# Reordering the tail of the output projection and its hand-over to the next projection: PE program order, PSUM release, and issue gates for pre-norm and residual adds

A Trainium2 kernel in Tile, reviewed for correctness before it was run.

## The reference

~~~python
import jax, jax.numpy as jnp
from jax import lax
import numpy as np
D_MODEL = 2048
BATCH = 1
SEQ = 256
DEPTH = 2
HEAD_DIM = 128
Q_BLOCK = 128
GRID_W = 64
ROPE_THETA = 10000.0
NORM_EPS = 1e-6
NEG_INF = -1e30
A_HEADS = 8
DILATED_BRANCHES = ((128, 1), (512, 4), (2048, 16))
B_Q_HEADS = 8
B_KV_HEADS = 2
B_GROUP = B_Q_HEADS // B_KV_HEADS
C_HEADS = 16
C_Q_RANK = 512
C_KV_RANK = 512
C_NOPE_DIM = 128
C_ROPE_DIM = 64
C_V_DIM = 128
D_FF = 5632
CONV_WIDTH = 3
A_QKV_COLS = 3 * A_HEADS * HEAD_DIM
B_Q_COLS = B_Q_HEADS * HEAD_DIM
B_KV_COLS = B_KV_HEADS * HEAD_DIM
IN0_COLS = A_QKV_COLS + B_Q_COLS + 2 * B_KV_COLS
MIX0_WIDTH = (A_HEADS + B_Q_HEADS) * HEAD_DIM
IN1_COLS = C_Q_RANK + C_KV_RANK + C_ROPE_DIM
MIX1_WIDTH = C_HEADS * C_V_DIM
kernel_name = 'hybrid_dilated_gqa_mla_convglu_encoder'
def rms_norm(x, g):
    xf = x.astype(jnp.float32)
    y = xf * lax.rsqrt(jnp.mean(xf * xf, axis=-1, keepdims=True) + NORM_EPS)
    return (y * g.astype(jnp.float32)).astype(x.dtype)
def rope_cos_sin(pos, dim):
    inv = ROPE_THETA ** (-jnp.arange(0, dim, 2, dtype=jnp.float32) / dim)
    ang = pos.astype(jnp.float32)[:, None] * inv[None, :]
    return jnp.cos(ang), jnp.sin(ang)
def apply_rope(x, cos, sin):
    xf = x.astype(jnp.float32)
    half = x.shape[-1] // 2
    x1, x2 = xf[..., :half], xf[..., half:]
    c = cos[None, :, None, :]
    s = sin[None, :, None, :]
    return jnp.concatenate([x1 * c - x2 * s, x2 * c + x1 * s], axis=-1).astype(x.dtype)
def axial_rope(x, row, col):
    half = x.shape[-1] // 2
    xr = apply_rope(x[..., :half], *rope_cos_sin(row, half))
    xc = apply_rope(x[..., half:], *rope_cos_sin(col, half))
    return jnp.concatenate([xr, xc], axis=-1)
def dense_block_attention(q, k, v, scale):
    bsz, seq, hk, grp, dq = q.shape
    dv = v.shape[-1]
    nb = seq // Q_BLOCK
    qb = jnp.swapaxes(q.reshape(bsz, nb, Q_BLOCK, hk, grp, dq), 0, 1)
    def one_block(qi):
        s = jnp.einsum('bqhgd,bkhd->bhgqk', qi, k, preferred_element_type=jnp.float32) * scale
        p = jax.nn.softmax(s, axis=-1)
        return jnp.einsum('bhgqk,bkhd->bqhgd', p.astype(v.dtype), v)
    out = lax.map(one_block, qb)
    return jnp.swapaxes(out, 0, 1).reshape(bsz, seq, hk * grp * dv)
def dilated_attention(q, k, v, scale):
    bsz, seq, heads, hd = q.shape
    nb = seq // Q_BLOCK
    qb = jnp.swapaxes(q.reshape(bsz, nb, Q_BLOCK, heads, hd), 0, 1)
    starts = jnp.arange(nb, dtype=jnp.int32) * Q_BLOCK
    def one_block(args):
        qi, s0 = args
        qpos = s0 + jnp.arange(Q_BLOCK, dtype=jnp.int32)
        outs, lses = [], []
        for (window, dil) in DILATED_BRANCHES:
            reach = window // (2 * dil)
            offs = dil * jnp.arange(-reach, reach + 1, dtype=jnp.int32)
            kpos = qpos[:, None] + offs[None, :]
            valid = (kpos >= 0) & (kpos < seq)
            idx = jnp.clip(kpos, 0, seq - 1)
            kg = k[:, idx]
            vg = v[:, idx]
            s = jnp.einsum('bqhd,bqjhd->bhqj', qi, kg, preferred_element_type=jnp.float32) * scale
            s = jnp.where(valid[None, None], s, NEG_INF)
            m = jnp.max(s, axis=-1, keepdims=True)
            e = jnp.exp(s - m)
            den = jnp.sum(e, axis=-1)
            o = jnp.einsum('bhqj,bqjhd->bqhd', (e / den[..., None]).astype(vg.dtype), vg,
                           preferred_element_type=jnp.float32)
            outs.append(o)
            lses.append(m[..., 0] + jnp.log(den))
        alpha = jax.nn.softmax(jnp.stack(lses, axis=0), axis=0)
        alpha = jnp.transpose(alpha, (0, 1, 3, 2))[..., None]
        return jnp.sum(alpha * jnp.stack(outs, axis=0), axis=0).astype(q.dtype)
    out = lax.map(one_block, (qb, starts))
    return jnp.swapaxes(out, 0, 1).reshape(bsz, seq, heads, hd)
def mixer_dilated_gqa(h, w_in, q_norm, k_norm, w_out, pos, row, col):
    bsz, seq, _ = h.shape
    proj = h @ w_in
    c1 = A_QKV_COLS
    c2 = c1 + B_Q_COLS
    c3 = c2 + B_KV_COLS
    a_qkv = proj[..., :c1].reshape(bsz, seq, 3, A_HEADS, HEAD_DIM)
    b_q = proj[..., c1:c2].reshape(bsz, seq, B_Q_HEADS, HEAD_DIM)
    b_k = proj[..., c2:c3].reshape(bsz, seq, B_KV_HEADS, HEAD_DIM)
    b_v = proj[..., c3:].reshape(bsz, seq, B_KV_HEADS, HEAD_DIM)
    scale = HEAD_DIM ** -0.5
    cos, sin = rope_cos_sin(pos, HEAD_DIM)
    a_q = apply_rope(a_qkv[:, :, 0], cos, sin)
    a_k = apply_rope(a_qkv[:, :, 1], cos, sin)
    o_a = dilated_attention(a_q, a_k, a_qkv[:, :, 2], scale).reshape(bsz, seq, A_HEADS * HEAD_DIM)
    b_q = axial_rope(rms_norm(b_q, q_norm), row, col)
    b_k = axial_rope(rms_norm(b_k, k_norm), row, col)
    b_q = b_q.reshape(bsz, seq, B_KV_HEADS, B_GROUP, HEAD_DIM)
    o_b = dense_block_attention(b_q, b_k, b_v, scale)
    return jnp.concatenate([o_a, o_b], axis=-1) @ w_out
def mixer_mla(h, w_in, q_a_norm, kv_a_norm, w_uq, w_ukv, w_out, pos):
    bsz, seq, _ = h.shape
    c = h @ w_in
    c_q = c[..., :C_Q_RANK]
    c_kv = c[..., C_Q_RANK:C_Q_RANK + C_KV_RANK]
    k_r = c[..., C_Q_RANK + C_KV_RANK:]
    cos, sin = rope_cos_sin(pos, C_ROPE_DIM)
    q = (rms_norm(c_q, q_a_norm) @ w_uq).reshape(bsz, seq, C_HEADS, C_NOPE_DIM + C_ROPE_DIM)
    q = jnp.concatenate([q[..., :C_NOPE_DIM], apply_rope(q[..., C_NOPE_DIM:], cos, sin)], axis=-1)
    kv = (rms_norm(c_kv, kv_a_norm) @ w_ukv).reshape(bsz, seq, C_HEADS, C_NOPE_DIM + C_V_DIM)
    k_nope, v = kv[..., :C_NOPE_DIM], kv[..., C_NOPE_DIM:]
    k_rope = apply_rope(k_r[:, :, None, :], cos, sin)
    k = jnp.concatenate([k_nope, jnp.broadcast_to(k_rope, (bsz, seq, C_HEADS, C_ROPE_DIM))], axis=-1)
    o = dense_block_attention(q[:, :, :, None, :], k, v, (C_NOPE_DIM + C_ROPE_DIM) ** -0.5)
    return o @ w_out
def depthwise_conv3(h, w, b):
    ch = h.shape[-1]
    y = lax.conv_general_dilated(h, w[:, None, :].astype(h.dtype), window_strides=(1,),
                                 padding=((CONV_WIDTH // 2, CONV_WIDTH // 2),),
                                 dimension_numbers=('NWC', 'WIO', 'NWC'),
                                 feature_group_count=ch)
    return y + b.astype(h.dtype)
def conv_glu(h, w_up, conv_w, conv_b, w_down):
    u = h @ w_up
    gate, val = u[..., :D_FF], u[..., D_FF:]
    gate = depthwise_conv3(gate, conv_w, conv_b)
    return (jax.nn.gelu(gate, approximate=False) * val) @ w_down
def setup_inputs(seed: int = 0) -> dict:
    key = jax.random.key(seed)
    ks = jax.random.split(key, 32)
    f32 = jnp.float32
    def w(k, shape, fan_in):
        return jax.random.normal(k, shape, f32) * fan_in ** -0.5
    def gain(k, n):
        return 1.0 + 0.02 * jax.random.normal(k, (n,), f32)
    return {
        'x': jax.random.normal(ks[0], (BATCH, SEQ, D_MODEL), f32),
        'l0_mix_pre': gain(ks[1], D_MODEL),
        'l0_w_in': w(ks[2], (D_MODEL, IN0_COLS), D_MODEL),
        'l0_q_norm': gain(ks[3], HEAD_DIM),
        'l0_k_norm': gain(ks[4], HEAD_DIM),
        'l0_w_out': w(ks[5], (MIX0_WIDTH, D_MODEL), MIX0_WIDTH),
        'l0_mix_post': gain(ks[6], D_MODEL),
        'l0_ffn_pre': gain(ks[7], D_MODEL),
        'l0_w_up': w(ks[8], (D_MODEL, 2 * D_FF), D_MODEL),
        'l0_conv_w': w(ks[9], (CONV_WIDTH, D_FF), CONV_WIDTH),
        'l0_conv_b': 0.02 * jax.random.normal(ks[10], (D_FF,), f32),
        'l0_w_down': w(ks[11], (D_FF, D_MODEL), D_FF),
        'l0_ffn_post': gain(ks[12], D_MODEL),
        'l1_mix_pre': gain(ks[13], D_MODEL),
        'l1_w_in': w(ks[14], (D_MODEL, IN1_COLS), D_MODEL),
        'l1_q_a_norm': gain(ks[15], C_Q_RANK),
        'l1_kv_a_norm': gain(ks[16], C_KV_RANK),
        'l1_w_uq': w(ks[17], (C_Q_RANK, C_HEADS * (C_NOPE_DIM + C_ROPE_DIM)), C_Q_RANK),
        'l1_w_ukv': w(ks[18], (C_KV_RANK, C_HEADS * (C_NOPE_DIM + C_V_DIM)), C_KV_RANK),
        'l1_w_out': w(ks[19], (MIX1_WIDTH, D_MODEL), MIX1_WIDTH),
        'l1_mix_post': gain(ks[20], D_MODEL),
        'l1_ffn_pre': gain(ks[21], D_MODEL),
        'l1_w_up': w(ks[22], (D_MODEL, 2 * D_FF), D_MODEL),
        'l1_conv_w': w(ks[23], (CONV_WIDTH, D_FF), CONV_WIDTH),
        'l1_conv_b': 0.02 * jax.random.normal(ks[24], (D_FF,), f32),
        'l1_w_down': w(ks[25], (D_FF, D_MODEL), D_FF),
        'l1_ffn_post': gain(ks[26], D_MODEL),
    }
def reference(x,
              l0_mix_pre, l0_w_in, l0_q_norm, l0_k_norm, l0_w_out, l0_mix_post,
              l0_ffn_pre, l0_w_up, l0_conv_w, l0_conv_b, l0_w_down, l0_ffn_post,
              l1_mix_pre, l1_w_in, l1_q_a_norm, l1_kv_a_norm, l1_w_uq, l1_w_ukv, l1_w_out,
              l1_mix_post, l1_ffn_pre, l1_w_up, l1_conv_w, l1_conv_b, l1_w_down, l1_ffn_post):
    bsz, seq, _ = x.shape
    rows = seq // GRID_W
    pos = jnp.arange(seq, dtype=jnp.int32)
    row = jnp.repeat(jnp.arange(rows, dtype=jnp.int32), GRID_W)
    col = jnp.tile(jnp.arange(GRID_W, dtype=jnp.int32), rows)
    layers = (
        dict(mix_pre=l0_mix_pre, mixer=(l0_w_in, l0_q_norm, l0_k_norm, l0_w_out), mix_post=l0_mix_post,
             ffn_pre=l0_ffn_pre, ffn=(l0_w_up, l0_conv_w, l0_conv_b, l0_w_down), ffn_post=l0_ffn_post),
        dict(mix_pre=l1_mix_pre, mixer=(l1_w_in, l1_q_a_norm, l1_kv_a_norm, l1_w_uq, l1_w_ukv, l1_w_out),
             mix_post=l1_mix_post, ffn_pre=l1_ffn_pre, ffn=(l1_w_up, l1_conv_w, l1_conv_b, l1_w_down),
             ffn_post=l1_ffn_post),
    )
    for i in range(DEPTH):
        p = layers[i]
        h = rms_norm(x, p['mix_pre'])
        if i % 2 == 0:
            m = mixer_dilated_gqa(h, *p['mixer'], pos, row, col)
        else:
            m = mixer_mla(h, *p['mixer'], pos)
        x = x + rms_norm(m, p['mix_post'])
        h = rms_norm(x, p['ffn_pre'])
        x = x + rms_norm(conv_glu(h, *p['ffn']), p['ffn_post'])
    return x
_drawn_inputs = setup_inputs
def setup_inputs(seed=0):
    import zlib
    import numpy as np
    out = dict(_drawn_inputs(seed))
    spreads = {}
    factors = {'l0_q_norm': 5.985,
     'l0_k_norm': 5.957,
     'l0_mix_post': 2.918,
     'l0_ffn_pre': 3.306,
     'l0_conv_b': 4.57,
     'l0_ffn_post': 4.868,
     'l1_mix_pre': 4.84,
     'l1_q_a_norm': 8.0,
     'l1_kv_a_norm': 5.088,
     'l1_mix_post': 18.488,
     'l1_ffn_pre': 13.273,
     'l1_conv_b': 19.311,
     'l1_ffn_post': 29.014}
    for name, (base, spread) in spreads.items():
        noise = np.random.default_rng([zlib.crc32(name.encode()), seed]).standard_normal(out[name].shape)
        drawn = base * np.exp(spread * noise) if base else spread * noise
        out[name] = __import__('jax').numpy.asarray(drawn.astype(out[name].dtype))
    for name, factor in factors.items():
        out[name] = (out[name] * factor).astype(out[name].dtype)
    return out
~~~

## The kernel before

This version passed the check below.

Parts that the change does not touch are left out, as marked.

~~~python
from collections import deque
from contextlib import ExitStack
import numpy as np
import concourse.bass as bass
import concourse.tile as tile
from concourse import mybir
F32 = mybir.dt.float32
F32R = mybir.dt.float32r
BF16 = mybir.dt.bfloat16
AF = mybir.ActivationFunctionType
ALU = mybir.AluOpType
AX = mybir.AxisListType
P = 128
T = 256
D = 2048
KD = D // P
DFF = 5632
KF = DFF // P
NFG = DFF // 512
HD = 128
EPS = 1e-6
NEG = -1e30
HOLD = 3
LAGS = 3, 2, 1
G_NAMES = ["l0_mix_pre", "l0_ffn_pre", "l1_mix_pre", "l1_ffn_pre",
           "l0_conv_w", "l0_conv_b", "l1_conv_w", "l1_conv_b"]
G_COLS = [16] * 4 + [3 * KF, KF] * 2
G_AT = {n: sum(G_COLS[:i]) for i, n in enumerate(G_NAMES)}
G_ALL = sum(G_COLS)
class Model:
    def __init__(self, ctx, tc, a, out):
        self.tc, self.nc, self.a, self.out = tc, tc.nc, a, out
        self.soon, self.bg, self.running = [], deque(), []
        self.held = deque()
        self.gate, self.lead, self.led = (), None, 8
        self.second = None
        pool = lambda name, **k: ctx.enter_context(tc.tile_pool(name=name, **k))
# ... lines 38 to 52 left out
    def tick(self, width=4):
        for item in list(self.soon):
            if self.ready(item[1]) and next(item[0], StopIteration) is StopIteration:
                self.soon.remove(item)
        while self.bg and len(self.running) < width and self.ready(self.bg[0][1]):
            self.running.append(self.bg.popleft()[0])
        for g in list(self.running):
# ... lines 60 to 72 left out
    def _load(self, i):
        if i >= len(self.chunks) or i in self.loaded or i < self.at or i in self.made:
            return
        raw = self.wp.tile([P, 1024], F32, tag="raw", name="raw", bufs=4)
        self.nc.sync.dma_start(out=raw, in_=self.chunks[i])
        self.loaded[i] = raw
    def _split(self, i, parts=1):
# ... lines 80 to 83 left out
        hi = self.wp.tile([P, 1024], F32R, tag="whi", name="whi", bufs=3)
        lo = self.wp.tile([P, 1024], F32R, tag="wlo", name="wlo", bufs=3)
        n = 1024 // parts
        with self.behind(self.gate):
            for j in range(parts):
                s = slice(n * j, n * j + n)
                self.nc.scalar.copy(hi[:, s], raw[:, s])
                self.nc.vector.tensor_tensor(out=lo[:, s], in0=raw[:, s], in1=hi[:, s].bitcast(F32),
                                             op=ALU.subtract)
        self.made[i] = (hi, lo)
    def behind(self, instructions):
        stack = ExitStack()
        for ins in instructions:
            stack.enter_context(self.tc.issue_after(ins.ins))
        return stack
    def weights(self, upto=None):
        i = self.at
        if upto is None:
            upto = i + (2 if self.lead else 3)
            self.follow()
        for j in range(i, upto):
            self._split(j)
        for j in range(upto, i + 6):
            self._load(j) if j < upto + 4 else None
        self.at += 1
        return self.made.pop(i)
    def follow(self):
        if self.lead and not next(self.lead, False):
            self.lead, self.gate = None, ()
    def psum(self, tag, dtype=F32):
        return self.ps.tile([P, 512], dtype, tag=tag, name="ps", bufs=4)
    def warm(self, n):
        ps = self.psum("acc")
        for _ in range(n):
            self.tc.keep_in_program_order(
                self.nc.tensor.matmul(ps[:, :T], self.zeros[:, :P], self.zeros, start=True, stop=True))
    def acc(self, n):
        while self.held and sum(k for _, k in self.held) + n > 4:
            self.finish(self.held.popleft()[0])
        return [self.psum("acc") for _ in range(n)]
    def evac(self, gen, n, after=()):
        self.now(gen, after)
        self.held.append((gen, n))
        return gen
    def mm3(self, ps, lh, ll, rh, rl, start, stop):
        mm = self.nc.tensor.matmul
        mm(ps, lh, rh, start=start, stop=False)
        mm(ps, lh, rl, start=False, stop=False)
        mm(ps, ll, rh, start=False, stop=stop)
    def proj_t(self, nk, x, tag):
        mm = self.nc.tensor.matmul
        out = [self.psum(tag) for _ in range(4)]
        for c in range(nk // 2):
            halves = self.by_halves()
            if halves:
                hi, lo = self.weights(self.at + 1)
                both = lambda a: a.rearrange("p (a t) -> p a t", a=2)
                for ts in halves:
                    for i in range(4):
                        for k in range(2):
                            s = slice(k * 512 + i * P, k * 512 + (i + 1) * P)
                            mm(both(out[i])[:, :, ts], hi[:, s], both(x(k))[:, :, ts],
                               start=k == 0 and ts.start == 0, stop=False)
                            mm(out[i][:, ts], lo[:, s], x(k)[:, ts], start=False, stop=False)
                self.tick()
                continue
            hi, lo = self.weights()
            for i in range(4):
                for kk in range(2):
                    k = 2 * c + kk
                    s = slice(kk * 512 + i * P, kk * 512 + (i + 1) * P)
                    mm(out[i], hi[:, s], x(k), start=k == 0, stop=False)
                    mm(out[i][:, :T], lo[:, s], x(k)[:, :T], start=False, stop=k == nk - 1)
            self.tick()
        return out
    def by_halves(self):
        second, self.second = self.second, None
        if second is None:
            return None
        def halves():
            yield slice(0, P)
            second()
            yield slice(P, T)
        return halves()
    def proj_tok(self, nk, x, order=None, before={}, hold=0):
        out = self.acc(2)
        order = order or list(range(nk))
        n = nk // 2
        def chunk(c, t, w):
            ts = slice(t * P, (t + 1) * P)
            for kk in range(2):
                k = 2 * c + kk
                s = slice(kk * 512, (kk + 1) * 512)
                xh, xl = x(order[k])
                self.mm3(out[t], xh[:, ts], xl[:, ts], w[0][:, s], w[1][:, s], k == 0, k == nk - 1)
        for c in range(n - hold):
            if c in before:
                before[c]()
            halves = self.by_halves()
            w = self.weights(self.at + 1 if halves else None)
            for t, _ in enumerate(halves or range(2)):
                chunk(c, t, w)
            self.tick()
        if hold:
            last = self.at + hold
            ws = [self.weights(last) for _ in range(hold)]
            for t in range(2):
                for c in range(n - hold, n):
                    chunk(c, t, ws[c - n + hold])
        return out
    def proj_small(self, x, n, nk):
        ps, = self.acc(1)
        v = ps[:, :2 * n].rearrange("p (t n) -> p t n", t=2)
        hi, lo = self.weights()
        for t in range(2):
            for k in range(nk):
                s = slice(k * n, (k + 1) * n)
                xh, xl = x(k)
                ts = slice(t * P, (t + 1) * P)
                self.mm3(v[:, t, :], xh[:, ts], xl[:, ts], hi[:, s], lo[:, s], k == 0, k == nk - 1)
        self.tick()
        return v
    def proj_pair(self, x):
        ps, = self.acc(1)
        v = ps.rearrange("p (i t) -> p i t", i=2)
        hi, lo = self.weights()
        for i in range(2):
            for k in range(4):
                s = slice(k * 256 + i * P, k * 256 + (i + 1) * P)
                xh, xl = x(k)
                self.mm3(v[:, i, :], hi[:, s], lo[:, s], xh, xl, k == 0, k == 3)
        self.tick()
        return v
    def turn(self, out, x):
        self.tc.keep_in_program_order(self.nc.tensor.transpose(out, x, self.ident_r))
    def turn_whole(self, out, x):
        self.tc.keep_in_program_order(self.nc.tensor.transpose(out, x, self.ident))
    def joined(self, sp, out, ps):
        b = sp.tile([P, T], F32, tag="half", name="half", bufs=2)
        self.nc.scalar.copy(b, ps[:, T:])
        self.nc.vector.tensor_tensor(out=out, in0=ps[:, :T], in1=b, op=ALU.add)
        return out
    def col(self, tag, n=1, bufs=2):
        return self.small.tile([P, n], F32, tag=tag, name=tag, bufs=bufs)
    def heron(self, s, v, r):
        nc = self.nc
        nc.vector.tensor_tensor(out=r, in0=s, in1=s, op=ALU.mult)
        nc.vector.tensor_tensor(out=r, in0=r, in1=v, op=ALU.add)
        nc.vector.reciprocal(out=r, in_=r)
        nc.vector.scalar_tensor_tensor(out=r, in0=s, scalar=2.0, in1=r, op0=ALU.mult, op1=ALU.mult)
    def rstd_over(self, ss, r, n, dim):
        nc = self.nc
        r2, v, s = self.col("r2", 2), self.col("v8", 8), self.col("s8", 8)
        v, s = (a[:, :2 * n].rearrange("p (t n) -> p t n", t=2) for a in (v, s))
        out = self.small.tile([P, 2, n], F32, tag=f"rr{n}", name="rr", bufs=4)
        nc.vector.scalar_tensor_tensor(out=r2, in0=r, scalar=1.0 / dim, in1=r, op0=ALU.mult, op1=ALU.mult)
        for t in range(2):
            nc.vector.tensor_scalar(out=v[:, t, :], in0=ss[:, t, :], scalar1=r2[:, t:t + 1], scalar2=EPS,
                                    op0=ALU.mult, op1=ALU.add)
        nc.scalar.activation(s, v, AF.Sqrt)
        self.heron(s, v, out)
        for t in range(2):
            nc.vector.tensor_scalar(out=out[:, t, :], in0=out[:, t, :], scalar1=r[:, t:t + 1], scalar2=None,
                                    op0=ALU.mult)
        return out
    def square_sums(self, acc, x):
        junk = self.small.tile([P, 512], BF16, tag="junk", name="junk", bufs=1)
        self.nc.scalar.activation(junk[:, :x.shape[-1]], x, AF.Square, accum_out=acc)
    def table(self, f, x):
        self.nc.scalar.activation(self.spare, x, f)
    def pre_norm(self, sp=None):
        nc = self.nc
        yield
        ss = self.small.tile([P, 2, 4], F32, tag="ss", name="ss", bufs=2)
        for c in range(4):
            while self.led <= 2 * c:
                yield
            for t in range(2):
                self.square_sums(ss[:, t, c:c + 1], self.x[c][:, t, :])
            yield
        tot, v, s = self.col("tot", 2), self.col("prev", 2), self.col("pres", 2)
        self.r = self.col("prer", 2)
        nc.vector.tensor_reduce(out=tot, in_=ss, op=ALU.add, axis=AX.X)
        nc.vector.tensor_scalar(out=v, in0=tot, scalar1=1.0 / D, scalar2=EPS, op0=ALU.mult, op1=ALU.add)
        nc.scalar.activation(s, v, AF.Sqrt)
        self.heron(s, v, self.r)
        yield
        if sp is not None:
            pb = self.psum("at")
            for t in range(2):
                nc.tensor.matmul(pb[:, t * P:(t + 1) * P], self.r[:, t:t + 1].broadcast_to([P, P]), self.ident,
                                 start=True, stop=True)
            self.rb = sp.tile([P, T], F32, tag="rb", name="rb", bufs=1)
            nc.vector.tensor_copy(self.rb, pb[:, :T])
    def gain(self, name, i=0):
        c = G_AT[name] + i
        return self.g[:, c:c + 1]
    def split(self, k, src, pre, ts=slice(0, T)):
        nc = self.nc
        c, j = divmod(k, 4)
        if self.xhl[c] is None:
            self.xhl[c] = self.act.tile([P, 4, 2, T], F32R, tag=f"xm{c}", name=f"xhl{c}")
        xh, xl = self.xhl[c][:, j, 0, ts], self.xhl[c][:, j, 1, ts]
        return self.parted_by(xh, xl, src, self.gain(pre, k))
    def x_parts(self):
        x = self.xhl
        return lambda k: (x[k // 4][:, k % 4, 0, :], x[k // 4][:, k % 4, 1, :])
    def out_proj(self, nk, parts, post, pre, order=None, before={}):
        nc = self.nc
        ss = self.small.tile([P, 2, 4], F32, tag="ss", name="ss", bufs=2)
        m, gains = [], []
        def gain_row(c):
            gb = self.small.tile([P, 512], F32, tag="gb", name="gb", bufs=2)
            nc.sync.dma_start(out=gb, in_=self.a["post"][post:post + 1, 512 * c:512 * c + 512].broadcast_to([P, 512]))
            gains.append(gb)
        def scaled(c, t):
            nc.vector.tensor_tensor(out=m[c][:, t, :], in0=ps[t], in1=gains[c], op=ALU.mult)
        gain_row(0)
        for c in range(3):
            gain_row(c + 1)
            ps = self.proj_tok(nk, parts, order, before if c == 0 else {})
            m.append(self.act.tile([P, 2, 512], F32, tag=f"xm{c + 1}", name=f"m{c}"))
            for t in range(2):
                self.square_sums(ss[:, t, c:c + 1], ps[t])
                scaled(c, t)
            if c == 1:
                self.table(AF.Sqrt, ss[:, 0, 1:2])
        part = self.col("part", 2)
        nc.vector.tensor_reduce(out=part, in_=ss[:, :, 0:3], op=ALU.add, axis=AX.X)
        nc.vector.tensor_scalar(out=part, in0=part, scalar1=1.0 / D, scalar2=EPS, op0=ALU.mult, op1=ALU.add)
        ps = self.proj_tok(nk, parts, order, hold=HOLD)
        m.append(self.small.tile([P, 2, 512], F32, tag="m3", name="m3", bufs=1))
        r = []
        def factor(t):
            cols = self.col("post", 4)
            acc, s, v, u = (cols[:, n:n + 1] for n in range(4))
            r.append(self.col("postr"))
            self.square_sums(acc, ps[t])
            nc.scalar.activation(s, acc, AF.Sqrt, scale=1.0 / D, bias=part[:, t:t + 1])
            nc.vector.tensor_scalar(out=v, in0=acc, scalar1=1.0 / D, scalar2=part[:, t:t + 1],
                                    op0=ALU.mult, op1=ALU.add)
            nc.vector.scalar_tensor_tensor(out=u, in0=s, scalar=s, in1=v, op0=ALU.mult, op1=ALU.add)
            nc.vector.reciprocal(out=u, in_=u)
            return nc.vector.tensor_scalar(out=r[t], in0=s, scalar1=2.0, scalar2=u, op0=ALU.mult, op1=ALU.mult)
        def add(c, t, s):
            x = self.x[c][:, t, s]
            return nc.vector.scalar_tensor_tensor(out=x, in0=m[c][:, t, s], scalar=r[t], in1=x,
                                                  op0=ALU.mult, op1=ALU.add)
        full = slice(0, 512)
        factor(0)
        if pre is None:
            scaled(3, 0)
            for t in range(2):
                if t:
                    factor(1)
                    scaled(3, 1)
                for c in range(4):
                    add(c, t, full)
                    nc.sync.dma_start(out=self.out[:, t, 512 * c:512 * c + 512], in_=self.x[c][:, t, :])
            return
        tp = [None] * 8
        def turns(p, t):
            if t == 0:
                tp[p] = self.psum("at").rearrange("p (i t) -> p i t", i=2)
            for i in range(2):
                k = 2 * p + i
                nc.tensor.transpose(tp[p][:, i, t * P:(t + 1) * P],
                                    self.x[k // 4][:, t, (k % 4) * P:(k % 4 + 1) * P], self.ident)
        self.xhl = [None] * 4
        self.led = 0
        def half(t):
            turns(0, t)
            ts = slice(t * P, (t + 1) * P)
            for i in range(2):
                gate = self.split(i, tp[0][:, i, ts], pre, ts)
            return gate
        add(0, 0, full)
        self._split(self.at)
        half(0)
        turns(1, 0)
        add(1, 0, full)
        turns(2, 0)
        turns(3, 0)
        add(2, 0, full)
        factor(1)
        def pair(p):
            c, h = divmod(p, 2)
            if c and h == 0:
                if c == 3:
                    scaled(3, 0)
                    scaled(3, 1)
                    add(c, 0, full)
                add(c, 1, full)
            if p > 3:
                turns(p, 0)
            turns(p, 1)
            for i in range(2):
                self.split(2 * p + i, tp[p][:, i, :], pre)
        def second():
            self.last = add(0, 1, slice(0, 256))
            with self.behind([self.last]):
                self.gate = half(1)
                add(0, 1, slice(256, 512))
            self.led, self.lead = 1, rest()
        def rest():
            for p in range(1, 8):
                with self.behind([self.last]):
                    pair(p)
                self.led = p + 1
                yield True
        self.second = second
    def attend(self, scores, sc, mask, v, v_gen, put, sp):
        nc, use = self.nc, self.use
        while use["p"] >= self.p_bufs:
            yield
        use["p"] += 1
        num = isinstance(sc, float)
        ps = self.psum("at").rearrange("p (i k) -> p i k", i=2)
        for i in range(2):
            pairs = scores(i)
            for n, (l, r) in enumerate(pairs):
                self.tc.keep_in_program_order(
                    nc.tensor.matmul(ps[:, i, :], l, r, start=n == 0, stop=n == len(pairs) - 1))
        nm, den = self.col("nm", 2, 3), self.col("den", 2, 3)
        p = sp.tile([P, 2, T], F32, tag="p", name="p", bufs=self.p_bufs)
        if mask is not None:
            for i in range(2):
                nc.vector.scalar_tensor_tensor(out=p[:, i, :], in0=ps[:, i, :], scalar=sc[:, i:i + 1],
                                               in1=mask[:, i, :], op0=ALU.mult, op1=ALU.add)
            nc.vector.tensor_reduce(out=nm, in_=p, op=ALU.max, axis=AX.X, negate=True)
        else:
            nc.vector.tensor_reduce(out=nm, in_=ps, op=ALU.max, axis=AX.X, negate=True)
            if num:
                nc.vector.tensor_scalar(out=nm, in0=nm, scalar1=sc, scalar2=None, op0=ALU.mult)
            else:
                nc.vector.tensor_tensor(out=nm, in0=nm, in1=sc, op=ALU.mult)
        for i in range(2):
            mul = 1.0 if mask is not None else sc if num else sc[:, i:i + 1]
            nc.scalar.activation(p[:, i, :], (ps if mask is None else p)[:, i, :], AF.Exp, bias=nm[:, i:i + 1],
                                 scale=mul, accum_out=den[:, i:i + 1])
        nc.vector.reciprocal(out=den, in_=den)
# ... lines 425 to 432 left out
        pT = sp.tile([P, 2, 2, T], F32R, tag="pT", name="pT", bufs=2)
# ... lines 434 to 444 left out
        for j in range(2):
            vh, vl = v(j)
            self.mm3(po, vh, vl, pT[:, 0, j, :], pT[:, 1, j, :], j == 0, j == 1)
        use["pT"] -= 1
        h, l = put
        nc.scalar.copy(h, po)
        nc.vector.tensor_tensor(out=l, in0=po, in1=h.bitcast(F32), op=ALU.subtract)
    def parted(self, hi, lo, x):
        self.nc.scalar.copy(hi, x)
        self.nc.vector.tensor_tensor(out=lo, in0=x, in1=hi.bitcast(F32), op=ALU.subtract)
    def parted_by(self, hi, lo, x, r):
        h = self.nc.scalar.activation(hi, x, AF.Copy, scale=r)
        return h, self.nc.vector.scalar_tensor_tensor(out=lo, in0=x, scalar=r, in1=hi.bitcast(F32),
                                                      op0=ALU.mult, op1=ALU.subtract)
    def mixed(self, sp):
        oh = [sp.tile([P, 4, T], F32R, name=f"oh{i}") for i in range(4)]
        ol = [sp.tile([P, 4, T], F32R, name=f"ol{i}") for i in range(4)]
        return lambda h: (oh[h // 4][:, h % 4, :], ol[h // 4][:, h % 4, :])
    def turned(self, sp, ps, n, block, tab, put, scale=None):
        nc = self.nc
        whole = []
        for t in range(2):
            x = ps[t][:, :n * P]
            y = sp.tile([P, 512], F32, tag="y", name="y", bufs=4)[:, :n * P]
            z = sp.tile([P, 512], F32, tag="z", name="z", bufs=1)[:, :n * P]
            heads = lambda a: a.rearrange("p (h f) -> p h f", f=P)
            blocks = lambda a: a.rearrange("p (h n s b) -> p h n s b", n=P // block // 2, s=2, b=block)
            sin = tab[:, t, 1].rearrange("p o (n s b) -> p o n s b", s=2, b=block)
            def times(out, a, b):
                if scale is not None and scale.__code__.co_argcount == 1:
                    nc.vector.scalar_tensor_tensor(out=out, in0=a, scalar=scale(t), in1=b,
                                                   op0=ALU.mult, op1=ALU.mult)
                else:
                    nc.vector.tensor_tensor(out=out, in0=a, in1=b, op=ALU.mult)
            times(heads(y), heads(x), tab[:, t, 0].broadcast_to([P, n, P]))
            for a in range(2):
                times(blocks(z)[:, :, :, a, :], blocks(x)[:, :, :, 1 - a, :],
                      sin[:, :, :, a, :].broadcast_to([P, n, P // block // 2, block]))
            nc.vector.tensor_tensor(out=y, in0=y, in1=z, op=ALU.add)
            if scale is not None and scale.__code__.co_argcount == 2:
                for i in range(n):
                    s = slice(i * P, (i + 1) * P)
                    nc.vector.tensor_scalar(out=y[:, s], in0=y[:, s], scalar1=scale(t, i), scalar2=None,
                                            op0=ALU.mult)
# ... lines 489 to 501 left out
    def first_x(self, sp):
        xt = []
        def load(p):
            xt.append(sp.tile([P, 2, T], F32, tag=f"k{p % 4}", name="xt", bufs=1))
# ... lines 506 to 521 left out
    def mixer0(self, pre):
        nc, tc, a = self.nc, self.tc, self.a
        with tc.tile_pool(name="mix0", bufs=1) as sp:
            self.first_x(sp)
            self.ident = self.const.tile([P, P], F32, name="ident")
            nc.scalar.dma_start(out=self.ident, in_=a["ident"])
            self.ident_r = self.const.tile([P, P], F32R, name="ident_r")
            x = self.x_parts()
# ... lines 530 to 532 left out
            table = lambda tag, name: sp.tile([P, 2, 2, 1, P], F32, tag=tag, name=name, bufs=1)
            tabA, tabB = [], [table("tab0", "tabB0"), table("tab1", "tabB1")]
            vB = sp.tile([P, 2, 2, 256], F32R, name="vB")
            kB = sp.tile([P, 2, 2, T], F32R, name="kB")
            def first_loads():
                for _ in range(5):
                    yield
                for c in range(4):
                    self.x[c] = self.act.tile([P, 2, 512], F32, name=f"x{c}")
                    nc.sync.dma_start(out=self.x[c], in_=a["x"][c])
                    if c == 1:
                        raw = table("tab2", "tabraw")
                        nc.sync.dma_start(out=raw, in_=a["ropeB"])
                        z = sp.tile([P, 512], F32, tag="z", name="z", bufs=1)
                        g = z[:, :256].rearrange("p (i o f) -> p i o f", i=2, o=1)
                        nc.sync.dma_start(out=g, in_=a["qk"].broadcast_to([P, 2, 1, P]))
                    yield
                turn = lambda v: v.rearrange("p t (n s b) -> p t n s b", s=2, b=32)
                for i in range(2):
                    nc.vector.tensor_tensor(out=tabB[i][:, :, 0, 0, :], in0=raw[:, :, 0, 0, :],
# ... lines 553 to 560 left out
                nc.sync.dma_start(out=tabA[0], in_=a["ropeA"])
                nc.scalar.copy(self.ident_r, self.ident)
            loads = self.now(first_loads())
            norm = self.now(self.pre_norm(), (loads,))
            def head_rstd(ps, n, factor, put):
                ss = self.small.tile([P, 2, n], F32, tag=f"hs{n}", name="hs", bufs=2)
                for t in range(2):
                    for i in range(n):
                        self.square_sums(ss[:, t, i:i + 1], ps[t][:, i * P:(i + 1) * P])
                yield
                rr = self.rstd_over(ss, self.r, n, HD)
                if factor != 1.0:
                    nc.vector.tensor_scalar(out=rr, in0=rr, scalar1=factor, scalar2=None, op0=ALU.mult)
                put.append(rr)
            def evac_kvB(ps):
# ... lines 576 to 578 left out
                yield from head_rstd(ps, 2, 1.0, got)
                yield from self.turned(sp, ps, 2, 32, tabB[1], lambda i: kB[:, i],
                                       lambda t, i: got[0][:, t, i:i + 1])
            def q_tiles():
                return [sp.tile([P, 2, T], F32R, tag=f"q{i}", name=f"q{i}", bufs=2) for i in range(4)]
            def evac_qB(ps, q, sc):
                yield from head_rstd(ps, 4, scale, sc)
                q += q_tiles()
                yield from self.turned(sp, ps, 4, 32, tabB[0], lambda i: q[i])
            def scores(q, k):
                def pairs(i):
                    bs = slice(i * P, (i + 1) * P)
                    return [(q[:, 0, bs], k[:, 0, :]), (q[:, 0, bs], k[:, 1, :]), (q[:, 1, bs], k[:, 0, :])]
                return pairs
            def headB(h, q, sc):
                kv = h // 4
                s = slice(kv * P, (kv + 1) * P)
                yield from self.attend(scores(q[h % 4], kB[:, kv]), sc[0][:, :, h % 4], None,
                                       lambda j: (vB[:, 0, j, s], vB[:, 1, j, s]), [kvB], o(8 + h), sp)
            def headA(h, q, k, v, v_gen, sc, mask):
                i = h % 4
                s = slice(i * P, (i + 1) * P)
                yield from self.attend(scores(q[i], k[i]), sc, mask[0], lambda j: (v[0][:, 0, j, s], v[0][:, 1, j, s]),
                                       v_gen, o(h), sp)
            kvB = self.evac(evac_kvB(self.proj_tok(KD, x)), 2, (norm,))
# ... lines 604 to 610 left out
            def evac_qA(ps, q, gi):
                if gi == 0:
                    mask.append(sp.tile([P, 2, T], F32, tag="tab1", name="mask", bufs=1))
                    nc.sync.dma_start(out=mask[0], in_=a["mask"])
                    nc.vector.tensor_scalar(out=scA, in0=self.r, scalar1=scale, scalar2=None, op0=ALU.mult)
                q += q_tiles()
                yield from self.turned(sp, ps, 4, 64, tabA[0], lambda i: q[i])
            def evac_kA(ps, k):
                k += [sp.tile([P, 2, T], F32R, tag=f"k{i}", name=f"k{i}", bufs=1) for i in range(4)]
                yield from self.turned(sp, ps, 4, 64, tabA[0], lambda i: k[i], lambda t: self.r[:, t:t + 1])
            def evac_vA(ps, v):
                v.append(sp.tile([P, 2, 2, 512], F32R, tag="v", name="v", bufs=1))
# ... lines 623 to 634 left out
    def mixer1(self, pre):
        nc, tc, a = self.nc, self.tc, self.a
        with tc.tile_pool(name="mix1", bufs=1) as sp:
# ... lines 638 to 641 left out
            tab = sp.tile([P, 2, 2, 1, 64], F32, name="tabC")
            nc.sync.dma_start(out=tab, in_=a["ropeC"])
            cq = sp.tile([P, 4, 2, T], F32R, name="cq")
            ckv = sp.tile([P, 4, 2, T], F32R, name="ckv")
            kr = sp.tile([P, 2, T], F32R, name="kr")
            nc.vector.memset(kr[64:, 1, :].bitcast(F32), 0.0)
            def latent(ps, row, out):
                g = sp.tile([P, 512], F32, tag="grow", name="grow", bufs=1)
                nc.sync.dma_start(out=g, in_=a["lat"][row:row + 1, :].broadcast_to([P, 512]))
                ss = self.small.tile([P, 2, 1], F32, tag="ls", name="ls", bufs=2)
                for t in range(2):
                    self.square_sums(ss[:, t, :], ps[t])
                rr = self.rstd_over(ss, self.r, 1, 512)
                whole = []
                for t in range(2):
                    y = sp.tile([P, 512], F32, tag="y", name="y", bufs=2)
# ... lines 658 to 667 left out
            def rope(y, z, v, n):
                nc.vector.tensor_tensor(out=y, in0=v, in1=tab[:, :, 0].broadcast_to([P, 2, n, 64]), op=ALU.mult)
                for h in range(2):
                    d, f = slice(32 * h, 32 * h + 32), slice(32 - 32 * h, 64 - 32 * h)
                    nc.vector.tensor_tensor(out=z[:, :, :, d], in0=v[:, :, :, f],
                                            in1=tab[:, :, 1, :, d].broadcast_to([P, 2, n, 32]), op=ALU.mult)
                nc.vector.tensor_tensor(out=y, in0=y, in1=z, op=ALU.add)
            def room(tag, n):
                t = sp.tile([P, 512], F32, tag=tag, name=tag, bufs=2 if tag == "y" else 1)
                return t[:, :2 * n * 64].rearrange("p (t h f) -> p t h f", t=2, f=64)
            def proj_kr():
                ps, = self.acc(1)
                hi, lo = self.weights()
                for k in range(KD):
                    s = slice(k * 64, (k + 1) * 64)
                    xhl = xs[k // 4][:, k % 4].rearrange("p a t -> p (a t)")
                    nc.tensor.matmul(ps[:64], hi[:, s], xhl, start=k == 0, stop=False)
                    nc.tensor.matmul(ps[:64, :T], lo[:, s], xhl[:, :T], start=False, stop=k == KD - 1)
                self.tick()
                return ps
            def evac_kr(ps):
                k, y, z = (room(tag, 1) for tag in ("grow", "y", "z"))
                raw = sp.tile([P, 512], F32, tag="p", name="raw", bufs=self.p_bufs)[:64]
                nc.scalar.copy(raw[:, T:], ps[:64, T:])
                nc.vector.tensor_tensor(out=raw[:, :T], in0=ps[:64, :T], in1=raw[:, T:], op=ALU.add)
                yield
                v = self.psum("at")[:, :2 * 64].rearrange("p (t f) -> p t f", t=2)
                for t in range(2):
                    nc.tensor.transpose(v[:, t, :], raw[:, t * P:(t + 1) * P], self.ident[:64, :64])
                hl = sp.tile([P, 2, 512], F32R, tag="hl", name="hl", bufs=2)
                tok = hl[:, 0, :].rearrange("p (t a b f) -> p t a b f", t=2, a=2, b=2)
# ... lines 699 to 710 left out
            def evac_qr(v, qr):
                v = v.rearrange("p t (h f) -> p t h f", f=64)
                y, z = room("y", 4), room("z", 4)
                tok = sp.tile([P, 2, 512], F32R, tag="hl", name="hl", bufs=2).rearrange(
# ... lines 715 to 718 left out
                qr.append(sp.tile([P, 4, T], F32R, tag="qr", name="qr", bufs=2))
# ... lines 720 to 729 left out
            evkr = self.evac(evac_kr(proj_kr()), 1, (evkv,))
            part = lambda c: (lambda k: (c[:, k, 0, :], c[:, k, 1, :]))
            heads = []
            for p in range(8):
# ... lines 734 to 737 left out
                def evac_qk(w, src, qk=qk, p=p):
                    if not qk:
                        qk.append(self.act.tile([P, 2, 2, 2, T], F32R, tag=f"xm{p % 4}", name="qk"))
                    self.parted(qk[0][:, src, :, 0, :], qk[0][:, src, :, 1, :], w)
                    yield
                def evac_v(w, v=v):
                    v.append(sp.tile([P, 2, 2, 256], F32R, tag="v", name="v", bufs=3))
# ... lines 745 to 750 left out
                def head(h, qk=qk, v=v, qr=qr, v_gen=v_gen):
                    i = h % 2
                    def scores(b):
                        bs = slice(b * P, (b + 1) * P)
                        qt, kt = qk[0][:, 0, i], qk[0][:, 1, i]
                        return [(qt[:, 0, bs], kt[:, 0, :]), (qt[:, 0, bs], kt[:, 1, :]), (qt[:, 1, bs], kt[:, 0, :]),
                                (qr[0][:, h % 4, bs], kr[:, 0, :]), (qr[0][:, h % 4, bs], kr[:, 1, :])]
                    s = slice(i * P, (i + 1) * P)
                    yield from self.attend(scores, scale, None, lambda j: (v[0][:, 0, j, s], v[0][:, 1, j, s]),
                                           v_gen, o(h), sp)
                new = [self.later(head(h), (evkr, evqr, eq, ek)) for h in (2 * p, 2 * p + 1)]
# ... lines 762 to 764 left out
    def ffn(self, layer, pre):
        nc, tc = self.nc, self.tc
        with tc.tile_pool(name=f"ffn{layer}", bufs=1) as sp:
            xs = self.xhl
            x = lambda k: xs[k // 4][:, k % 4].rearrange("p a t -> p (a t)")
            gh = [sp.tile([P, 4, T], F32R, name=f"gh{i}") for i in range(NFG)]
            gl = [sp.tile([P, 4, T], F32R, name=f"gl{i}") for i in range(NFG)]
            cw = lambda j, c: self.gain(f"l{layer}_conv_w", j * KF + c)
            norm = self.now(self.pre_norm(sp))
            for gi in range(NFG):
# ... lines 775 to 777 left out
                for i in range(4):
                    c = 4 * gi + i
                    g = self.joined(sp, sp.tile([P, T], F32, tag="g", name="g", bufs=2), pg[i])
                    y = sp.tile([P, T], F32, tag="yf", name="yf", bufs=4)
                    nc.vector.tensor_tensor(out=g, in0=g, in1=self.rb, op=ALU.mult)
                    nc.scalar.activation(y, g, AF.Identity, scale=cw(1, c), bias=self.gain(f"l{layer}_conv_b", c))
                    nc.vector.scalar_tensor_tensor(out=y[:, 1:], in0=g[:, :T - 1], scalar=cw(0, c), in1=y[:, 1:],
                                                   op0=ALU.mult, op1=ALU.add)
                    nc.vector.scalar_tensor_tensor(out=y[:, :T - 1], in0=g[:, 1:], scalar=cw(2, c),
                                                   in1=y[:, :T - 1], op0=ALU.mult, op1=ALU.add)
                    nc.scalar.activation(y, y, AF.Gelu)
                    act.append(y)
                pv = self.proj_t(KD, x, "at")
                for i in range(4):
                    u = self.joined(sp, sp.tile([P, T], F32, tag="u", name="u", bufs=2), pv[i])
                    nc.vector.tensor_tensor(out=u, in0=u, in1=self.rb, op=ALU.mult)
                    nc.vector.tensor_tensor(out=u, in0=u, in1=act[i], op=ALU.mult)
                    self.parted(gh[gi][:, i, :], gl[gi][:, i, :], u)
            g = lambda k: (gh[k // 4][:, k % 4, :], gl[k // 4][:, k % 4, :])
            return self.out_proj(KF, g, 2 * layer + 1, pre)
    def run(self):
# ... lines 799 to 801 left out
        self.g = self.const.tile([P, G_ALL], F32, name="gains")
        nc.scalar.dma_start(out=self.g, in_=a["gains"])
        one = self.small.tile([P, 2], F32, name="one", bufs=1)
# ... lines 805 to 807 left out
        self.zeros = self.const.tile([P, T], BF16, name="zeros")
# ... lines 809 to 815 left out
    def all_chunks(self):
        a = self.a
        groups = lambda w, gs: [w[g, c] for g in gs for c in range(w.shape[1])]
        out = groups(a["w_in0"], [8, 6, 7, 0, 2, 4, 1, 3, 5])
        out += [a["w_out0"][g, c] for g in range(4) for c in (4, 5, 6, 7, 0, 1, 2, 3)]
# ... lines 821 to 850 left out
def kernel(**inp):
# ... lines 852 to 875 left out
    aps = {k[3:]: nc.dram_tensor(k, v.shape, mybir.dt.from_np(v.dtype), kind="ExternalInput").ap()
           for k, v in arr.items()}
    out = nc.dram_tensor("out_x", (2, P, D), F32, kind="ExternalOutput").ap().rearrange("t p f -> p t f")
# ... lines 879 to 883 left out
~~~

## The change

The change shortens the stretch between the last output-projection matmul and the first matmuls of the following layer part. It pins the first chunk's matmuls and the first transposes to program order on TensorE and starts the next pair of input columns in the middle of the second token half. It empties the last two projection banks before the second factor is computed. Residual adds, splits and pre-norm square sums that are not urgent are queued behind the split that the second half waits for.

~~~diff
--- before.py
+++ after.py
@@ -124,13 +124,14 @@
     def evac(self, gen, n, after=()):
         self.now(gen, after)
         self.held.append((gen, n))
         return gen
-    def mm3(self, ps, lh, ll, rh, rl, start, stop):
+    def mm3(self, ps, lh, ll, rh, rl, start, stop, kept=False):
         mm = self.nc.tensor.matmul
-        mm(ps, lh, rh, start=start, stop=False)
-        mm(ps, lh, rl, start=False, stop=False)
-        mm(ps, ll, rh, start=False, stop=stop)
+        keep = self.tc.keep_in_program_order if kept else lambda ins: None
+        keep(mm(ps, lh, rh, start=start, stop=False))
+        keep(mm(ps, lh, rl, start=False, stop=False))
+        keep(mm(ps, ll, rh, start=False, stop=stop))
     def proj_t(self, nk, x, tag):
         mm = self.nc.tensor.matmul
         out = [self.psum(tag) for _ in range(4)]
         for c in range(nk // 2):
@@ -141,11 +142,15 @@
                 for ts in halves:
                     for i in range(4):
                         for k in range(2):
                             s = slice(k * 512 + i * P, k * 512 + (i + 1) * P)
-                            mm(both(out[i])[:, :, ts], hi[:, s], both(x(k))[:, :, ts],
-                               start=k == 0 and ts.start == 0, stop=False)
-                            mm(out[i][:, ts], lo[:, s], x(k)[:, ts], start=False, stop=False)
+                            self.tc.keep_in_program_order(
+                                mm(both(out[i])[:, :, ts], hi[:, s], both(x(k))[:, :, ts],
+                                   start=k == 0 and ts.start == 0, stop=False))
+                            self.tc.keep_in_program_order(
+                                mm(out[i][:, ts], lo[:, s], x(k)[:, ts], start=False, stop=False))
+                        if ts.start and i == 0:
+                            self.follow()
                 self.tick()
                 continue
             hi, lo = self.weights()
             for i in range(4):
@@ -168,22 +173,24 @@
     def proj_tok(self, nk, x, order=None, before={}, hold=0):
         out = self.acc(2)
         order = order or list(range(nk))
         n = nk // 2
-        def chunk(c, t, w):
+        def chunk(c, t, w, kept=False):
             ts = slice(t * P, (t + 1) * P)
             for kk in range(2):
                 k = 2 * c + kk
                 s = slice(kk * 512, (kk + 1) * 512)
                 xh, xl = x(order[k])
-                self.mm3(out[t], xh[:, ts], xl[:, ts], w[0][:, s], w[1][:, s], k == 0, k == nk - 1)
+                self.mm3(out[t], xh[:, ts], xl[:, ts], w[0][:, s], w[1][:, s], k == 0, k == nk - 1, kept)
+                if kept and t == 1 and kk == 0:
+                    self.follow()
         for c in range(n - hold):
             if c in before:
                 before[c]()
             halves = self.by_halves()
             w = self.weights(self.at + 1 if halves else None)
             for t, _ in enumerate(halves or range(2)):
-                chunk(c, t, w)
+                chunk(c, t, w, bool(halves))
             self.tick()
         if hold:
             last = self.at + hold
             ws = [self.weights(last) for _ in range(hold)]
@@ -257,10 +264,11 @@
         ss = self.small.tile([P, 2, 4], F32, tag="ss", name="ss", bufs=2)
         for c in range(4):
             while self.led <= 2 * c:
                 yield
-            for t in range(2):
-                self.square_sums(ss[:, t, c:c + 1], self.x[c][:, t, :])
+            with self.behind(self.gate):
+                for t in range(2):
+                    self.square_sums(ss[:, t, c:c + 1], self.x[c][:, t, :])
             yield
         tot, v, s = self.col("tot", 2), self.col("prev", 2), self.col("pres", 2)
         self.r = self.col("prer", 2)
         nc.vector.tensor_reduce(out=tot, in_=ss, op=ALU.add, axis=AX.X)
@@ -346,10 +354,12 @@
             if t == 0:
                 tp[p] = self.psum("at").rearrange("p (i t) -> p i t", i=2)
             for i in range(2):
                 k = 2 * p + i
-                nc.tensor.transpose(tp[p][:, i, t * P:(t + 1) * P],
-                                    self.x[k // 4][:, t, (k % 4) * P:(k % 4 + 1) * P], self.ident)
+                ins = nc.tensor.transpose(tp[p][:, i, t * P:(t + 1) * P],
+                                          self.x[k // 4][:, t, (k % 4) * P:(k % 4 + 1) * P], self.ident)
+                if p < 2:
+                    self.tc.keep_in_program_order(ins)
         self.xhl = [None] * 4
         self.led = 0
         def half(t):
             turns(0, t)
@@ -358,37 +368,34 @@
                 gate = self.split(i, tp[0][:, i, ts], pre, ts)
             return gate
         add(0, 0, full)
         self._split(self.at)
-        half(0)
+        with self.behind(half(0)):
+            add(1, 0, full)
+        scaled(3, 0)
         turns(1, 0)
-        add(1, 0, full)
-        turns(2, 0)
-        turns(3, 0)
-        add(2, 0, full)
+        scaled(3, 1)
         factor(1)
         def pair(p):
             c, h = divmod(p, 2)
             if c and h == 0:
-                if c == 3:
-                    scaled(3, 0)
-                    scaled(3, 1)
+                if c > 1:
                     add(c, 0, full)
                 add(c, 1, full)
-            if p > 3:
+            if p > 1:
                 turns(p, 0)
             turns(p, 1)
             for i in range(2):
                 self.split(2 * p + i, tp[p][:, i, :], pre)
         def second():
-            self.last = add(0, 1, slice(0, 256))
-            with self.behind([self.last]):
+            last = add(0, 1, slice(0, 256))
+            with self.behind([last]):
                 self.gate = half(1)
                 add(0, 1, slice(256, 512))
             self.led, self.lead = 1, rest()
         def rest():
             for p in range(1, 8):
-                with self.behind([self.last]):
+                with self.behind(self.gate):
                     pair(p)
                 self.led = p + 1
                 yield True
         self.second = second
~~~

## The check

The check is the build for the chip, then a run in the instruction-level simulator with its race detector on. The run must end, and the outputs must be finite and agree with the reference within bounds. The ways it can end:

A. it passes
B. a data race: two accesses to the same memory (SBUF, PSUM or DRAM) that nothing orders, a PSUM bank conflict among them
C. a semaphore race: a wait that different increments can meet, or an increment or clear that is not ordered with a wait and can change what the wait sees
D. deadlock or hang: instructions wait on each other for ever, whether the build finds the cycle, the simulator stops, or the run times out
E. NaN or inf turns up in an output or on the way
F. wrong values: finite, but they differ from the reference by more than the check allows
G. a read of memory that was never written or still holds another tile's data, or an access out of bounds
H. the build refuses the kernel: no space, an operand or instruction that the hardware rules do not allow, or a check of the builder such as low-precision accumulation
I. the chip stops the program with an error

## The review, before the run

The riskiest part is pinning PE order. A pinned instruction must not wait for a slot whose release lies behind a later pinned PE instruction.

**PSUM "acc" (4 banks).** The four projections of `out_proj` each take two tiles, so the last `ps` holds two banks. The FFN's `proj_t` then takes four, so `out[2]` and `out[3]` need that last `ps` released. Under the old order the release came in `pair(6)`, behind `turns` on PE. With pinned first-half matmuls that could have closed a cycle. The change moves `scaled(3, 0)` and `scaled(3, 1)` ahead, beside `factor(1)`. Every reader of `ps` is now traced before the first pinned matmul and depends on no later PE work. The MLA path takes only `self.acc(2)`.

**PSUM "at" (4 banks).** `tp[0]` and `tp[1]` are opened early. From `p > 1` on, `turns(p, 0)` and `turns(p, 1)` sit together in `pair(p)`, followed by the splits that read them. At most two tiles wait on later code, against four before. Earlier tenants, attention tiles or the last `pv`, have all their readers traced by then.

**Pinned order.** The sequence is `turns(0,0)`, `turns(1,0)`, first-half matmuls, `turns(0,1)`, second-half matmuls of `out[0]` (or `kk == 0`), `turns(1,1)`, the rest. `turns(0,1)` needs `add(0, 1, slice(0, 256))`, hence `factor(1)`. `turns(1,1)` needs `add(0, 1, slice(256, 512))`, traced in `second()`. Neither depends on a later PE instruction.

**Coverage of adds.** (0,0) and (1,0) are in the opening. (0,1) is in `second`, in two pieces. (1,1) is in `pair(2)`, (2,0) and (2,1) in `pair(4)`, (3,0) and (3,1) in `pair(6)`. Each runs once and before the transposes that read it. `if c > 1` matches the removal of `add(2, 0, full)` from the opening.

**Tags xm1 to xm3.** `xhl[1]` replaces `m[0]` at `pair(2)`, `xhl[2]` replaces `m[1]` at `pair(4)`, and `xhl[3]` replaces `m[2]` at `pair(6)`. The last add from each `m` is traced earlier in every case. `m3` has one buffer and is written earlier now. Its previous tenant's last reader belongs to the previous `out_proj`.

**Count of `follow`.** `rest` yields seven times. The extra call in chunk 0 traces `pair(1)`, chunks 1 to 6 trace pairs 2 to 7, and chunk 7 exhausts the generator and clears `gate`. Chunk c needs pair c, which is always traced. The gate is empty before the next `out_proj`.

**`led`.** Square sums of `x[c]` wait while `self.led <= 2 * c`. Thresholds 1, 3, 5 and 7 match `second`, `pair(2)`, `pair(4)` and `pair(6)`, so no stale `x` is read.

**Gates.** `half` returns the pair from `parted_by`, an ACT and a DVE instruction, already used that way by `_split`. `behind(self.gate)` adds edges from later instructions to earlier ones only. No `yield` lies inside a `with`. `half(0)` is evaluated before its context opens.

**Written bits.** The first-half matmul with `start` clears the bank's bits. Second-half columns are then overwritten at first touch and accumulated afterwards. This is the accumulation scheme in the Trainium skill's "PSUM — Partial Sum Buffer". The order of matmuls per bank is unchanged and now pinned.

**ACT and DVE on one bank.** `square_sums` and `scaled` both read `ps[t]`, as in the earlier loop over `c`. Tile's tracking orders them.

**Python.** `bool(halves)` does not consume the generator. `mm3` without `kept` calls a harmless lambda. No visible code still reads `self.last`.

**Numerics.** Same operands, same accumulation order, same formulas.

The place deserving least trust is the pinned first-half matmuls on `out[2]` and `out[3]`, since they alone depend on the moved `scaled` calls for bank release. The trace closes this. What remains is the hidden code, such as another user of `self.last` or an unexpected pinned instruction.

A 0.90, B 0.015, C 0.005, D 0.04, E 0.005, F 0.01, G 0.01, H 0.01, I 0.005

Forecast: A

## The result

The version passed the check.

## An earlier try

An earlier version of this change deadlocked:

~~~text
DeadlockException: Deadlock detected!
Tile gb_7999 (needed by I-8000, InstDMACopy from kernel.py::306) is waiting for a slot of tag 'gb' (without tag= or offset=, a tile's tag is its name) of pool 'small' (bufs=2); all of that tag's slots are held by gb_2755, gb_7997.
Tile raw_3182 (needed by I-3183, InstDMACopy from kernel.py::77) is waiting for a slot of tag 'raw' (without tag= or offset=, a tile's tag is its name) of pool 'wp' (bufs=4); all of that tag's slots are held by raw_2991, raw_3009, raw_3011, raw_3115.
Tile ps_3113 (needed by I-3125, InstMatmult from kernel.py::146) is waiting for a slot of tag 'acc' of pool 'ps' (bufs=4); all of that tag's slots are held by ps_2913, ps_2914, ps_3111, ps_3112.
If the tiles on a line above must be live at the same time, raise bufs= for their tag or give some of them another tag.
  line 888, in kernel: with tile.TileContext(nc) as tc, ExitStack() as ctx:
~~~

From that version to this one:

~~~diff
--- before.py
+++ after.py
@@ -119,23 +119,24 @@
                 self.nc.tensor.matmul(ps[:, :T], self.zeros[:, :P], self.zeros, start=True, stop=True))
     def acc(self, n):
         while self.held and sum(k for _, k in self.held) + n > 4:
             self.finish(self.held.popleft()[0])
         return [self.psum("acc") for _ in range(n)]
     def evac(self, gen, n, after=()):
         self.now(gen, after)
         self.held.append((gen, n))
         return gen
-    def mm3(self, ps, lh, ll, rh, rl, start, stop):
+    def mm3(self, ps, lh, ll, rh, rl, start, stop, kept=False):
         mm = self.nc.tensor.matmul
-        return (mm(ps, lh, rh, start=start, stop=False),
-                mm(ps, lh, rl, start=False, stop=False),
-                mm(ps, ll, rh, start=False, stop=stop))
+        keep = self.tc.keep_in_program_order if kept else lambda ins: None
+        keep(mm(ps, lh, rh, start=start, stop=False))
+        keep(mm(ps, lh, rl, start=False, stop=False))
+        keep(mm(ps, ll, rh, start=False, stop=stop))
     def proj_t(self, nk, x, tag):
         mm = self.nc.tensor.matmul
         out = [self.psum(tag) for _ in range(4)]
         for c in range(nk // 2):
             halves = self.by_halves()
             if halves:
                 hi, lo = self.weights(self.at + 1)
                 both = lambda a: a.rearrange("p (a t) -> p a t", a=2)
                 for ts in halves:
@@ -167,36 +168,34 @@
         def halves():
             yield slice(0, P)
             second()
             yield slice(P, T)
         return halves()
     def proj_tok(self, nk, x, order=None, before={}, hold=0):
         out = self.acc(2)
         order = order or list(range(nk))
         n = nk // 2
-        def chunk(c, t, w, kept=None):
+        def chunk(c, t, w, kept=False):
             ts = slice(t * P, (t + 1) * P)
             for kk in range(2):
                 k = 2 * c + kk
                 s = slice(kk * 512, (kk + 1) * 512)
                 xh, xl = x(order[k])
-                for ins in self.mm3(out[t], xh[:, ts], xl[:, ts], w[0][:, s], w[1][:, s], k == 0, k == nk - 1):
-                    if kept:
-                        self.tc.keep_in_program_order(ins)
+                self.mm3(out[t], xh[:, ts], xl[:, ts], w[0][:, s], w[1][:, s], k == 0, k == nk - 1, kept)
                 if kept and t == 1 and kk == 0:
                     self.follow()
         for c in range(n - hold):
             if c in before:
                 before[c]()
             halves = self.by_halves()
             w = self.weights(self.at + 1 if halves else None)
             for t, _ in enumerate(halves or range(2)):
-                chunk(c, t, w, halves)
+                chunk(c, t, w, bool(halves))
             self.tick()
         if hold:
             last = self.at + hold
             ws = [self.weights(last) for _ in range(hold)]
             for t in range(2):
                 for c in range(n - hold, n):
                     chunk(c, t, ws[c - n + hold])
         return out
     def proj_small(self, x, n, nk):
@@ -366,26 +365,25 @@
             turns(0, t)
             ts = slice(t * P, (t + 1) * P)
             for i in range(2):
                 gate = self.split(i, tp[0][:, i, ts], pre, ts)
             return gate
         add(0, 0, full)
         self._split(self.at)
         with self.behind(half(0)):
             add(1, 0, full)
+        scaled(3, 0)
         turns(1, 0)
+        scaled(3, 1)
         factor(1)
         def pair(p):
             c, h = divmod(p, 2)
             if c and h == 0:
-                if c == 3:
-                    scaled(3, 0)
-                    scaled(3, 1)
                 if c > 1:
                     add(c, 0, full)
                 add(c, 1, full)
             if p > 1:
                 turns(p, 0)
             turns(p, 1)
             for i in range(2):
                 self.split(2 * p + i, tp[p][:, i, :], pre)
         def second():
~~~

## Which parts matter

Each of these was run through the same check:

- the change without its part at lines 178 to 185 (from `self.mm3(out[t], xh[:, ts], xl[:, ts], w[0][:, s], w[1][:, s], k == 0,`) of the kernel before: passed the check

## Why

The riskiest place is the release of the two "acc" banks of the last `proj_tok` in `out_proj`. The earlier try shows the slip that breaks it.

In code order, the holders come first: the two tiles of the last projection, consistent with ps_2913 and ps_2914. Next come the four tiles of `proj_t`. The message names ps_3111 and ps_3112 as holders and ps_3113 as waiter, so two old and two new banks fill `bufs=4`. The waiter is I-3125, from kernel.py::146. If raw_3115 and its DMA at 3116 come just before the matmuls, 3117 to 3124 are the eight for `i` = 0 and 1, and I-3125 is the first one into `out[2]`.

In that try `scaled(3, 0)` and `scaled(3, 1)`, the last readers of the old banks, came third, in `pair(6)`. With `pair(1)` traced inside chunk 0 and one pair per later chunk, that is chunk 5.

The cycle follows from the lines. The first-half matmul on `out[2]` waits for a bank that `scaled` frees. `rest` traces `scaled` under `with self.behind(self.gate)`, so on DVE it stands behind the split of `half(1)`. That split reads `turns(0, 1)`. `turns(0, 1)` is pinned, and program order puts it after the first-half matmuls. The stuck gb_2755 fits this: it is consistent with the last gain row, whose only readers are the two `scaled(3, ·)` calls.

The version before had the late `scaled` too, but it pinned neither the matmuls nor the transposes. Its pairs were gated by `self.last`, an add that needs no later PE work.

This version calls `scaled(3, 0)`, `scaled(3, 1)` and `factor(1)` in the opening, outside every gate. All readers of the old banks are traced before the first pinned matmul. `square_sums` and `scaled` read the finished projection, and `scaled` also the gain row; none of them reads a transpose or a later matmul.

The same diff also moves the `keep` calls into `mm3` and passes `bool(halves)`. A generator object is already truthy, so passing `bool(halves)` should not alter what is pinned. The waiting matmul is in `proj_t`, not in `mm3`.

The `proj_tok` path takes `self.acc(2)`: two old plus two new banks make four, so pinning there does not wait for the last projection's two banks. The run without lines 178 to 185 passed, so the pins and the extra `follow` there are not needed to pass this check.

Other places:

- **"at" banks.** Of the tiles in `tp`, only `tp[0]` and `tp[1]` are opened by the end of the first chunk. The early try already had this, and its message names no "at" tile.
- **Order of pairs.** Chunk c needs pair c. The extra `self.follow()` traces `pair(1)` in chunk 0, chunks 1 to 6 trace pairs 2 to 7, and chunk 7 ends the generator and clears `gate`. Tracing a pair after the chunk that reads it would leave the split unwritten or `xhl[c]` unset.
- **Adds.** Dropping `add(2, 0, full)` from the opening is matched by `if c > 1`. Keeping both would add `m[2]` to the first token half twice and give wrong values.
- **Written bits.** `start=k == 0 and ts.start == 0` is true only in the first half. A second `start` in the same bank would clear the bits of the first half's columns.

Undoing only the move of `scaled` was not run. Nor were the pins in `proj_t`, the gate on the square sums and the reduced early transposes taken out one by one. Whether the change saves time is not shown.

## On a chip

No run on a chip is shown. ACT's `square_sums` and DVE's `scaled` read the same PSUM banks, and the Trainium skill's page "PSUM — Partial Sum Buffer" says that even two reads by different engines on one bank and quadrant at the same time raise an error and can return wrong data. Here avoiding that rests on the ordering Tile generates, and the schedule's speed on silicon stays open.

## The review in hindsight

The review was right. The deciding step was counting "acc" banks: "`out[2]` and `out[3]` need that last `ps` released", and then checking that every reader of `ps` is now traced before the first pinned matmul. The earlier try's message shows a tile waiting for such a bank, and the diff from it moves the two `scaled(3, ·)` calls ahead, besides rearranging the `keep` calls. The closing paragraph also named the right place for least trust.

Two steps were loose. The review says the release came "behind `turns` on PE" but not through what: in the old `pair(6)` the `scaled` calls stand before that pair's `turns` and do not read them. What ties them to PE in the failing order is `with self.behind(self.gate)`, whose DVE member needs `turns(0, 1)`.

The gates were closed with "adds edges from later instructions to earlier ones only". That alone does not rule out a deadlock over slots, because the failing try's gates pointed backwards too. The cycle closed through a slot whose release was traced later than the waiter. The bank count covers this, so the verdict stands.

## What to carry to other kernels

When a change pins instructions to program order, count the slots of each tag at each pinned instruction that opens a new tile, and find the last reader of every tile still holding a slot. If that reader is traced later and sits behind a gate that depends on later pinned work, the build can deadlock even though every added edge points backwards. Moving the last readers ahead of the pinned stretch and outside the gate removes that link; the other tags still have to be checked. A path with enough slots for old and new tiles together, such as two plus two of four, does not wait for that release, though any other holder of the tag must be counted too.
